# A change to a kernel

A Trainium2 kernel in raw Bass. Each change is traced through the code before it is run; then its result is given, and at the end why.

## The inputs

From the reference program:

~~~python
D_MODEL = 1024
BATCH = 1
SEQ = 512
DEPTH = 1
D_MIX = D_MODEL
ATTN_HEAD_DIM = 64
ATTN_HEADS = (D_MIX // 2) // ATTN_HEAD_DIM
ATTN_KV_HEADS = 2
ATTN_WIDTH = ATTN_HEADS * ATTN_HEAD_DIM
ATTN_KV_WIDTH = ATTN_KV_HEADS * ATTN_HEAD_DIM
WINDOW = 128
BLOCK = 128
ROPE_THETA = 10000.0
GLA_HEADS = 4
GLA_WIDTH = D_MIX - ATTN_WIDTH
GLA_DV = GLA_WIDTH // GLA_HEADS
GLA_DK = GLA_DV // 2
GLA_QK_WIDTH = GLA_HEADS * GLA_DK
GLA_GATE_RANK = 16
GLA_GATE_TAU = 16.0
GLA_CHUNK = 64
D_FF = 2816
PLE_DIM = 256
EPS = 1e-6
IN_SIZES = (ATTN_WIDTH, ATTN_KV_WIDTH, ATTN_KV_WIDTH,
            GLA_QK_WIDTH, GLA_QK_WIDTH, GLA_WIDTH, GLA_GATE_RANK, GLA_WIDTH)
D_IN = sum(IN_SIZES)
DEPTH_2 = 2
CHUNK = 64
Q_BLOCK = 128
ROPE_THETA_2 = 500000.0
ROPE_FRACTION = 4
NORM_EPS = 1e-6
N_MIXERS = 2
DIFF_HEAD_DIM = 64
DIFF_HEADS = D_MODEL // (2 * DIFF_HEAD_DIM)
DIFF_V_DIM = 2 * DIFF_HEAD_DIM
DSA_HEAD_DIM = 64
DSA_HEADS = D_MODEL // DSA_HEAD_DIM
DSA_Q_RANK = D_MODEL // 4
def setup_inputs(seed=0):
    out = dict(first_inputs(seed))
    for name, value in second_inputs(seed + 1).items():
        if name != "x":
            out[name + "_2"] = value
    return out
def setup_inputs(seed=0):
    import zlib
    import numpy as np
    out = dict(_drawn_inputs(seed))
    spreads = {}
    factors = {'q_norm': 7.131,
     'k_norm': 6.378,
     'attn_sinks': 7.237,
     'gla_b_gate': 2.745,
     'ple_gate_norm': 4.716,
     'norm_mix_2': 2.681,
     'norm_mlp_2': 2.733,
     'diff_q_norm_2': 5.074,
     'diff_k_norm_2': 5.011,
     'diff_lam_k1_2': 6.801,
     'diff_subln_2': 4.07,
     'dsa_cq_norm_2': 7.723,
     'dsa_q_norm_2': 8.0,
     'dsa_k_norm_2': 8.0}
    for name, (base, spread) in spreads.items():
        noise = np.random.default_rng([zlib.crc32(name.encode()), seed]).standard_normal(out[name].shape)
        drawn = base * np.exp(spread * noise) if base else spread * noise
        out[name] = __import__('jax').numpy.asarray(drawn.astype(out[name].dtype))
    for name, factor in factors.items():
        out[name] = (out[name] * factor).astype(out[name].dtype)
    return out
~~~

## The kernel

This version passes the check below. Parts that the changes do not touch are left out, as marked.

~~~python
from contextlib import ExitStack
import math
import numpy as np
import concourse.bass as bass
from concourse import mybir
F32 = mybir.dt.float32
F32R = mybir.dt.float32r
BF16 = mybir.dt.bfloat16
I32 = mybir.dt.int32
U8 = mybir.dt.uint8
ALU = mybir.AluOpType
ACT = mybir.ActivationFunctionType
AX = mybir.AxisListType
P = 128
D = 1024
S = 512
KT = D // P
NT = S // P
BC = 256
EPS = 1e-6
BIG = 1e30
# ... lines 22 to 77 left out
    at, n = {}, 0
# ... lines 79 to 96 left out
def program(nc, io, out):
    at = plan()
    NB = at["end"]
    ctx = ExitStack()
    with ctx:
# ... lines 102 to 104 left out
        def sem(name):
            if name not in sems:
                sems[name] = ctx.enter_context(nc.semaphore(name))
            return sems[name]
        x_res = sb("x_res", [P, KT, S])
        w_raw = sb("w_raw", [P, 2, KT * BC])
        w_hi = sb("w_hi", [P, 2, KT * BC], F32R)
        w_lo = sb("w_lo", [P, 2, KT * BC], F32R)
# ... lines 113 to 115 left out
        KB = KT * S * 4
# ... lines 117 to 124 left out
        xg2_hi, xg2_lo, h2_hi, h2_lo, free_x2, free_h2 = h_hi, h_lo, xg_hi, xg_lo, free_h, free_x
        level = alias("level", [P, 8, P], U8, 2 * KB + 14 * S * 4)
        wgu = alias("wgu", [16, 256], F32, 2 * KB + 15 * S * 4)
        rstd = alias("rstd", [P, S], F32, 4 * KB)
# ... lines 129 to 131 left out
        buf_c = sb("buf_c", [P, 2, S])
# ... lines 133 to 146 left out
        kmask = nc.alloc_sbuf_tensor_at("kmask", [P, NT - 1, 2 * S], BF16, offset=arena_at + 8192 * 4)
# ... lines 148 to 174 left out
        PACK = {"dq": 0, "dk": 2, "qi": 4, "kx": 5, "sq": 6, "sk": 8}
# ... lines 176 to 181 left out
        def wait_lo(e, c, j=0):
            e.wait_ge(sem("lo_done"), 2 * j + (c + 1))
        def load(e, c, j, src, nk=KT, cols=BC):
            if c >= 2 or not isinstance(j, int):
                e.wait_ge(sem("lo_done"), 2 * j + (c - 1))
            dst = w_raw[:, c % 2, :].rearrange("p (k f) -> p k f", f=BC)[:, 0:nk, 0:cols]
            e.dma_start(dst, src).then_inc(sem(f"landed{c % 2}"), 16)
        def used(c):
            if c == at["dsa"] + 3:
                return 2 * 2 * BC
            return KT * BC
        def hi(e, c, j=0):
            if c >= NB:
                return
            e.wait_ge(sem(f"landed{c % 2}"), 16 * j + 16 * (c // 2 + 1))
            if c >= 2:
                e.wait_ge(sem("pe_blk"), 2 * j + (c - 1))
            n = used(c)
            e.activation(w_hi[:, c % 2, 0:n], w_raw[:, c % 2, 0:n], ACT.Copy).then_inc(sem("hi_done"), 1)
        def lo(e, c, j=0):
            if c >= NB:
                return
            e.wait_ge(sem("hi_done"), 2 * j + (c + 1))
            n = used(c)
            e.tensor_tensor(w_lo[:, c % 2, 0:n], w_raw[:, c % 2, 0:n], w_hi[:, c % 2, 0:n].bitcast(F32),
                            ALU.subtract).then_inc(sem("lo_done"), 1)
# ... lines 208 to 225 left out
        k2 = arena[:, 0:4096].rearrange("p (k t) -> p k t", t=S)
        v2 = arena[:, 4096:8192].rearrange("p (n f) -> p n f", n=NT)
        q2 = free_h2[:, 0:KT, :]
        qi = arena[:, 8192:10240].rearrange("p (k t) -> p k t", t=S)
        ki = arena[:, 10240:10752]
# ... lines 231 to 237 stand in the diff
        def bank0(h):
            return psum[:, 6 - 2 * h:8 - 2 * h, :]
        def heads8(v):
            return v.rearrange("p c (g k) -> p (c g) k", k=P)
        emb_sum, emb_rms, pos_row = sig[:, 0, :], sig[:, 1, :], sig[0:1, 2, :]
# ... lines 243 to 251 left out
        ql = [free_h[:, 15, :], buf_c[:, 0, :], buf_c[:, 1, :], free_x[:, 12, :], free_x[:, 15, :], cos_t[:, :],
# ... lines 253 to 264 left out
        first_mask, band_mask, chunk_mask = mask_bf[:, 0:512], mask_bf[:, 256:512], mask_bf[:, 512:640]
        widx = sm[:, 32:64].rearrange("p (n h) -> p n h", n=NT)
        no_sinks = sm[:, 88:96]
        top8 = sm[:, 80:88]
        GN = {
# ... lines 270 to 273 left out
            "dk": dict(tiles=[(k2[:, t, :], k2[:, t, :], t, gains[:, G_DK:G_DK + 1]) for t in range(KT)], sel=0,
                       pairs=[k2[:, 2 * i:2 * i + 2, :] for i in range(4)]),
            "kx": dict(tiles=[(kw, ki, 0, None)], pairs=[kw.unsqueeze(1)], sel=0),
            "sk": dict(tiles=[(k2[:, t, :], k2[:, t, :], t, gains[:, G_SK:G_SK + 1]) for t in range(KT)], sel=0,
                       pairs=[k2[:, 2 * i:2 * i + 2, :] for i in range(4)]),
# ... lines 279 to 286 left out
        def squares(name, i):
            if name == "sq":
                return GN[name]["pairs"][i]
            return (buf_a, buf_b, buf_c, sq)[i] if name == "sub" else sq
# ... lines 291 to 303 left out
        def _(sp):
# ... lines 305 to 309 left out
            def row(r, src):
# ... lines 311 to 391 left out
            def load_proj():
                c = at["proj"]
                sp.wait_ge(sem("lo_done"), c - 1)
                sp.dma_start(w_raw[:, c % 2, :].rearrange("p (k f) -> p k f", k=2),
                             rows(io["ple_w_proj"][0], 0, 2)).then_inc(sem(f"landed{c % 2}"), 16)
            ffn("ffn2", GROUPS1, io["ffn2_w_gate"][0], io["ffn2_w_up"][0], io["ffn2_w_down"][0], between=load_proj)
            plain("gate", io["ple_w_gate"][0], 4)
            def gather(r, name, z, i):
                if name == "sq":
                    sp.wait_ge(*((sem("up_copied"), 7) if i == 0 else (sem("evac"), at["dsa"] + 8)))
# ... lines 402 to 433 left out
            def load2(c, w, cols):
                sp.wait_ge(sem("lo_done"), c - 1)
                sp.dma_start(w_raw[:, c % 2, 0:2 * cols].rearrange("p (k f) -> p k f", k=2),
                             rows(w, 0, 2)).then_inc(sem(f"landed{c % 2}"), 16)
# ... lines 438 to 443 left out
            sp.wait_ge(sem("evac"), c + 4)
# ... lines 445 to 480 left out
        def _(pe):
# ... lines 482 to 487 left out
            def begin(c, j=0):
                wait_lo(pe, c, j)
                if c >= 2 or not isinstance(j, int):
                    pe.wait_ge(sem("evac"), 2 * j + (c - 1))
# ... lines 492 to 505 left out
            def tok_part(c, m, width, per_bank, after=None, a=(xg_hi, xg_lo), mid=None):
                for t in range(NT):
                    dst = two(c, m + t // per_bank)[:, (t % per_bank) * width:(t % per_bank + 1) * width]
                    ts = slice(t * P, (t + 1) * P)
# ... lines 510 to 621 left out
            pe.wait_ge(sem("evac"), c + 4)
# ... lines 623 to 677 left out
            pe.wait_ge(sem("evac"), c + 10)
# ... lines 679 to 837 left out
            def pairs_attention(name, dsa, early=False):
# ... lines 839 to 841 left out
                def scores(u):
# ... lines 843 to 846 left out
                    if dsa:
                        if g == 0:
                            pe.wait_ge(sem("kmask_done"), n)
                        if u < 2:
                            pe.wait_ge(sem("evac"), c + 11 + u)
# ... lines 852 to 904 left out
                if dsa:
# ... lines 906 to 913 left out
            pe.wait_ge(sem("evac"), c + 12)
# ... lines 915 to 924 left out
            c = at["dsa"]
            def dots(n, heads):
                for hh in heads:
                    u = 8 * (n - 1) + hh
                    if u == 0:
                        pe.wait_ge(*turned_back(PACK["qi"]))
                        pe.wait_ge(*turned_back(PACK["kx"]))
                        pe.wait_ge(sem("kswap"), 48)
                    if u >= 2:
                        pe.wait_ge(sem("dot_relu"), u - 1)
                    hs = slice(HD * (hh % 2), HD * (hh % 2) + HD)
                    mm(bank[6 + u % 2][:, 0:(n + 1) * P], qi[hs, hh // 2, n * P:(n + 1) * P],
                       ki[hs, 0:(n + 1) * P]).then_inc(sem("dots"), 1)
            def up(c, n_tiles, width, after=None):
                begin(c)
                pe.wait_ge(*use("cq", "_out", 2))
                for t in range(n_tiles):
                    if t >= 2:
                        pe.wait_ge(sem("up_copied"), (0 if n_tiles == 4 else 3) + t - 1)
                    for k in range(2):
                        wt = slice(k * width + t * P, k * width + (t + 1) * P)
                        last = mm3(pair_bank(c, t), (w_hi[:, c % 2, wt], w_lo[:, c % 2, wt]),
# ... lines 947 to 950 left out
            def widx_rows():
                pe.wait_ge(sem("evac"), c + 3)
# ... lines 953 to 955 left out
            def in_k1(k):
# ... lines 957 to 962 left out
                if k == 5:
                    gn_stat("sk", 0)
                if k == 6:
                    rope_turn(PACK["kx"])
            def in_k2(k):
                if k == 2:
# ... lines 969 to 984 stand in the diff
                if h == 0:
                    pe.wait_ge(*use("sk", "_nrm", 8))
                else:
                    pe.wait_ge(sem("rs_q"), 1)
                    pe.wait_ge(sem("rope_sin"), PACK["sk"] + 2)
                for cc in range(2):
                    mm(bank0(h)[:, cc, :].rearrange("p (g k) -> p g k", k=P), ident_bf[:],
                       chunk_mask.unsqueeze(1).to_broadcast([P, 4, P]), True, False)
                for g in range(4):
                    for cc in range(2):
                        hs = slice(HD * cc, HD * cc + HD)
                        last = mm(bank0(h)[:, cc, g * P:(g + 1) * P], q2[hs, 4 * h + g, 0:P], k2[hs, 4 * h + g, 0:P],
                                  False, g == 3)
                last.then_inc(sem("n0_s"), 1)
            def first_transposes(h):
                pe.wait_ge(sem("n0_prob"), h + 1)
                for g in range(4):
                    for cc in range(2):
                        part = slice(g * P, (g + 1) * P)
                        last = pe.transpose(bank0(h)[:, cc, part], p0[h][:, cc, part], ident[:])
                last.then_inc(sem("n0_t"), 1)
            def first_values(h):
                pe.wait_ge(sem("n0_ptc"), h + 1)
                pe.wait_ge(sem("evac"), c + 10 + 2 * h)
                for g in range(4):
                    for cc in range(2):
                        head, part = 2 * (4 * h + g) + cc, slice(g * P, (g + 1) * P)
                        last = mm(bank[6 + h][HD * cc:HD * cc + HD, part], v2[:, 0, head * HD:(head + 1) * HD],
                                  pt0[h][:, cc, part])
                last.then_inc(sem("n0_pv"), 1)
            def in_v(b, i):
                j = 8 * b + i
                if j in (0, 2, 4, 6):
                    gn_step("sk", j)
                    gn_step("sk", j + 1)
# ... lines 1020 to 1023 left out
                if j in (7, 9):
                    rope_turn(PACK["sk"] + (j - 7) // 2)
# ... lines 1026 to 1049 left out
            pe.wait_ge(sem("evac"), c + 12)
# ... lines 1051 to 1053 left out
            pe.wait_ge(sem("evac"), NB)
# ... lines 1055 to 1063 left out
        def _(act):
# ... lines 1065 to 1078 left out
            def ffn(name, groups, p, gated, p_next, between=None, before_down=None):
                stats(p)
                for g, tiles in enumerate(groups):
                    c, h0, s0 = at[name, g, "up"], hcount[0], scount[0]
                    hcount[0] += tiles // 2
                    def gated_pair(j, first=False):
                        if first:
                            hi(act, c + 2, j)
                        act.wait_ge(sem("evac"), 2 * j + (c + 1))
                        a(buf_c[:], buf_a[:], ACT.Silu).then_inc(sem("silu"), 1)
# ... lines 1089 to 1111 left out
                    for i in range(4):
                        if g == len(groups) - 1 and p_next is not None:
                            act.wait_ge(sem("evac"), c + i + 1)
# ... lines 1115 to 1170 left out
            for i in range(10):
                hi(act, c + 2 + i)
                if i < 3:
                    act.wait_ge(sem("evac"), c + i + 1)
                    gn_square("gq", i)
                if i == 4:
# ... lines 1177 to 1179 left out
                    a(buf_c[:], buf_c[:], ACT.Exp, scale=-1.0).then_inc(sem("gate_exp"), 1)
                    act.wait_ge(sem("gate_exp"), 1)
                    a(buf_c[:], buf_c[:], ACT.Ln, bias=one[:]).then_inc(sem("gate_ln"), 1)
# ... lines 1183 to 1224 left out
            act.wait_ge(sem("evac"), at["mix"] + 10)
# ... lines 1226 to 1234 left out
            def wout(name, p):
                c = at[name]
                for i in range(4):
                    act.wait_ge(sem("evac"), c + i + 1)
# ... lines 1239 to 1245 left out
            def embed(g):
                if g == 0:
                    c = at["proj"]
                    act.wait_ge(sem("ssq_done"), 21)
                    for t in range(KT):
# ... lines 1251 to 1257 left out
                        done = sem("emb_copied") if t < KT - 1 else sem("evac")
# ... lines 1259 to 1264 left out
            ffn("ffn2", GROUPS1, 2, True, 3, between=embed, before_down=p_split)
            stats(3)
            c = at["gate"]
            for i in range(4):
                act.wait_ge(sem("evac"), c + i + 1)
                a(sig[:, 2 * i:2 * i + 2, :], buf_a[:], ACT.Sigmoid).then_inc(sem("sig"), 1)
                hi(act, c + 2 + i)
# ... lines 1272 to 1276 left out
            for i in range(12):
                hi(act, c + 2 + i)
                if i < 8:
                    act.wait_ge(sem("evac"), c + i + 1)
# ... lines 1281 to 1283 left out
            def pairs_attention(name, dsa):
                units = MASK_UNITS if dsa else PAIR_UNITS
                def exp(u):
# ... lines 1287 to 1290 left out
                    for cc in range(2):
                        g, n = units[u]
                        last = a(free_x2[:, 2 * (u % 3) + cc, 0:w], bank[2 * ((u + dsa) % 2) + cc][:, 0:w], ACT.Exp,
                                 scale=rs_q[:, n, 2 * g + cc:2 * g + cc + 1] if dsa else 1.0,
                                 bias=sm[:, so + cc:so + cc + 1], accum_out=sm[:, so + 2 + cc:so + 3 + cc])
                    last.then_inc(use(name, "_exp")[0], 1)
                def ptc(u):
# ... lines 1298 to 1301 left out
                    if dsa:
# ... lines 1303 to 1306 left out
                def out_tile(g):
                    act.wait_ge(*use(name, "_pv", 4 * (g + 1)))
                    if dsa:
# ... lines 1310 to 1319 left out
                for u, (g, n) in enumerate(units):
                    ptc(u)
                    if u + 2 < len(units):
                        exp(u + 2)
                    if u % NT == 1 and u > NT:
# ... lines 1325 to 1331 stand in the diff
                out_tile(len(units) // NT - 1)
            pairs_attention("a2", False)
            gn_rms("sub")
            gn_split("sub", h2_hi)
            wout("wout2", 5)
            ffn("mlp0", GROUPS2, 5, False, 6)
            c = at["dsa"]
            stats(6)
            def relus(n, heads=range(8)):
                for hh in heads:
                    u, w = 8 * (n - 1) + hh, (n + 1) * P
                    act.wait_ge(sem("dots"), u + 1)
                    if u >= 2:
                        act.wait_ge(sem("dot_acc"), u - 1)
                    a(buf_c[:, u % 2, 0:w], bank[6 + u % 2][:, 0:w], ACT.Relu).then_inc(sem("dot_relu"), 1)
            def up_copies(b, n, dst, done=0, between=None):
                for t in range(n):
# ... lines 1349 to 1352 left out
                    a(dst[:, t, :], pair_bank(b, t), ACT.Copy).then_inc(sem("up_copied") if t < n - 1 else sem("evac"), 1)
                    if between:
                        between(t)
            def v_copies(b, f0):
# ... lines 1357 to 1360 left out
                last.then_inc(sem("evac"), 1)
            hi(act, c + 2)
            act.wait_ge(sem("evac"), c + 1)
            gn_square("cq", 0)
            gn_rms("cq")
            hi(act, c + 3)
            gn_split("cq", cq_hi)
            hi(act, c + 4)
            act.wait_ge(sem("evac"), c + 3)
            gn_square("kx", 0)
            up_copies(c + 3, 4, qi, between=lambda t: gn_rms("kx") if t == 2 else None)
            hi(act, c + 5)
            gn_square("sk", 0)
            hi(act, c + 6)
# ... lines 1375 to 1385 stand in the diff
                else:
                    act.wait_ge(sem("pe_blk"), c + 8)
                ins = a(sq_sq[:, t, :], pair_bank(c + 7, t), ACT.Square)
                if t % 2:
# ... lines 1390 to 1396 stand in the diff
                    act.wait_ge(sem("evac"), c + 7)
# ... lines 1398 to 1404 stand in the diff
                for cc in range(2):
                    for g in range(4):
                        i, part = 4 * cc + g, slice(g * P, (g + 1) * P)
                        head = 2 * (4 * h + g) + cc
                        last = a(p0[h][:, cc, part], bank0(h)[:, cc, part], ACT.Exp, scale=rs_q[:, 0, head:head + 1],
# ... lines 1410 to 1418 left out
            hi(act, c + 9)
            gn_rms("sq")
            v_copies(c + 8, 0)
            hi(act, c + 10)
            first_exp(0)
            v_copies(c + 9, BC)
            hi(act, c + 11)
# ... lines 1426 to 1430 left out
            hi(act, c + 12)
# ... lines 1432 to 1441 left out
        def _(dve):
            chain = [0]
            def link(ins):
                chain[0] += 1
                ins.then_inc(sem("dve_chain"), 1)
                dve.wait_ge(sem("dve_chain"), chain[0])
            def tt(o, x, y, op):
                return dve.tensor_tensor(o, x, y, op)
            def stt(o, x, s_, y, op0, op1):
                return dve.scalar_tensor_tensor(out=o, in0=x, scalar=s_, in1=y, op0=op0, op1=op1)
            def ts(o, x, s1, s2, op0, op1=None):
                if op1 is None:
                    return dve.tensor_scalar(o, x, s1, None, op0)
                return dve.tensor_scalar(o, x, s1, s2, op0, op1)
            def fin(p, t):
                dve.wait_ge(sem("xg_hi_done"), 8 * p + t + 1)
                stt(xg(p)[1][:, t, :], x_res[:, t, :], ngain(p, t), xg(p)[0][:, t, :].bitcast(F32),
                    ALU.mult, ALU.subtract).then_inc(sem("xg_done"), 1)
            def stats(p):
                dve.wait_ge(sem("rms"), p + 1)
                link(dve.reciprocal(rstd[:], rstd[:]))
                if p in (1, 4, 6):
                    link(dve.reciprocal(rstd_tok[:], rstd_tok[:]))
            def evac_scaled(c, dst, j=0, ms=(0, 1)):
                dve.wait_ge(sem("pe_blk"), 2 * j + (c + 1))
                for m in ms:
                    last = tt(dst[:, m, :], two(c, m), rstd[:], ALU.mult)
                last.then_inc(sem("evac"), 1)
            def evac_tok(c, dst, f0):
# ... lines 1471 to 1474 left out
                last.then_inc(sem("evac"), 1)
            def residual(c, i, scale, p_next):
# ... lines 1477 to 1480 left out
                last.then_inc(sem("evac"), 1)
# ... lines 1482 to 1486 left out
            def ffn(name, groups, p, gated, scale, p_next, between=None, before_down=None):
                hid_hi, hid_lo = hidden(p)
                stats(p)
                for g, tiles in enumerate(groups):
                    c, h0, s0 = at[name, g, "up"], hcount[0], scount[0]
                    hcount[0] += tiles // 2
                    def gated_pair(j, first=False):
# ... lines 1494 to 1496 left out
                        dve.wait_ge(sem("evac"), 2 * j + (c + 2))
                        dve.wait_ge(sem("silu"), j + (s0 + 1))
                        tt(buf_d[:], buf_b[:], buf_c[:], ALU.mult).then_inc(sem("hmul"), 1)
                        dve.wait_ge(sem("h_hi_done"), j + (h0 + 1))
                        tt(hid_lo[:, bass.ds(2 * j, 2), :], buf_d[:], hid_hi[:, bass.ds(2 * j, 2), :].bitcast(F32),
                           ALU.subtract).then_inc(sem("h_done"), 1)
                        lo(dve, c + 3, j)
                    def square_pair(j, first=False):
                        if first:
                            lo(dve, c + 2, j)
                        for s_ in range(2):
                            evac_scaled(c + s_, buf_b, j)
                            dve.wait_ge(sem("evac"), 2 * j + (c + s_ + 1))
                            stt(buf_d[:], buf_b[:], 0.0, buf_b[:], ALU.max, ALU.mult).then_inc(sem("hmul"), 1)
                            dve.wait_ge(sem("h_hi_done"), 2 * j + (h0 + s_ + 1))
                            ht = bass.ds(4 * j + 2 * s_, 2)
                            tt(hid_lo[:, ht, :], buf_d[:], hid_hi[:, ht, :].bitcast(F32),
                               ALU.subtract).then_inc(sem("h_done"), 1)
# ... lines 1515 to 1532 left out
            def gn_rsqrt(name):
                dve.wait_ge(*use(name, "_rms", 1))
                link(dve.reciprocal(rs_sq[:], rs_sq[:]))
                for n in range(NT):
                    last = dve.tensor_copy(rs_wide[0:16, n * P:(n + 1) * P], rs_sq[32 * n:32 * n + 16, :])
                link(last)
                link(dve.tensor_copy(rs_hi[:], rs_wide))
                tt(rs_lo[:], rs_wide, rs_hi[:].bitcast(F32), ALU.subtract).then_inc(use(name, "_rs")[0], 1)
# ... lines 1541 to 1549 left out
            def gq_out(i, o):
                dve.wait_ge(*use("gq", "_rot", i + 1))
                tt(buf_b[:, i % 2, :], bank[4 + i % 2], sin_t[:], ALU.mult).then_inc(use("gq", "_sin")[0], 1)
                dve.wait_ge(*use("gq", "_sin", i + 1))
                dve.wait_ge(*use("gq", "_cos", i + 1))
                tt(o, buf_b[:, i % 2, :], buf_c[:, i % 2, :], ALU.add).then_inc(use("gq", "_out")[0], 1)
# ... lines 1556 to 1563 left out
            def rope(r):
# ... lines 1565 to 1567 left out
                tt(buf_b[:, r % 2, :], bank[5], sin_t[:], ALU.mult).then_inc(sem("rope_sin"), 1)
                dve.wait_ge(sem("rope_sin"), r + 1)
                dve.wait_ge(sem("rope_cos"), r + 1)
                tt(buf_b[:, r % 2, :], buf_b[:, r % 2, :], buf_a[:, r % 2, :], ALU.add).then_inc(sem("rope_sum"), 1)
            def gn_split(name, dhi, dlo, rsqrt=True):
# ... lines 1573 to 1576 left out
                for i, (z, o, idx, g) in enumerate(tiles):
# ... lines 1578 to 1582 left out
                    tt(dlo[:, o, :], scaled(name, i), dhi[:, o, :].bitcast(F32), ALU.subtract).then_inc(use(name, "_out")[0], 1)
# ... lines 1584 to 1587 left out
            def angles(k):
# ... lines 1589 to 1594 left out
                for _ in range(3):
                    part = few_bits(left)
# ... lines 1597 to 1601 left out
                ts(cos_t[:], cos_t[:], -1.0, math.pi / 2, ALU.mult, ALU.add).then_inc(sem("angles"), 1)
            def setup(g):
# ... lines 1604 to 1615 left out
                ts(sm[0:8, 66:74], ident[0:8, 0:8], gains[0:8, G_SINK:G_SINK + 1], None, ALU.mult).then_inc(sem("lam_prod"), 1)
# ... lines 1617 to 1648 left out
            last.then_inc(sem("evac"), 1)
            lo(dve, c + 4)
            dve.wait_ge(sem("pe_blk"), c + 4)
            tt(glr, two(c + 3, 0)[0:16, :], rstd[0:16, :], ALU.mult).then_inc(sem("evac"), 1)
# ... lines 1653 to 1663 left out
            stt(buf_c[:], buf_a[:], -1.0, buf_a[:], ALU.mult, ALU.max).then_inc(sem("gate_abs"), 1)
# ... lines 1665 to 1678 left out
            def gla_args(l):
# ... lines 1680 to 1682 left out
                tt(odd(ql[l], l), b[:, :, 1, :], ref, ALU.subtract).then_inc(sem("gla_d"), 1)
            def gla_keys(l):
                dve.wait_ge(sem("gla_e"), (2, 4, 5, 8, 9, 10, 11)[FORMED.index(l)])
                ke = blocks(flat(kl[l]), l)[:, :, 0, :]
                tt(ke, ke, blocks(flat(gk), l)[:, :, 0, :], ALU.mult).then_inc(sem("gla_k"), 1)
# ... lines 1688 to 1704 left out
            tt(gkx.rearrange("p m (t s) -> p (m t) s", s=P), c4.rearrange("p m t s -> p (m t) s")[:, :, P - 1:P].to_broadcast([P, 2 * NT, P]),
               c4.rearrange("p m t s -> p (m t) s"), ALU.subtract).then_inc(sem("gla_d"), 1)
# ... lines 1707 to 1716 left out
            tt(gkx, gkx, gk, ALU.mult).then_inc(sem("gla_kx"), 1)
            def a1_max(h):
# ... lines 1719 to 1726 left out
                tt(sm[:, so + 12:so + 16].rearrange("p (a b) -> p a b", b=2), low, sink, ALU.subtract).then_inc(sem("a1_m"), 1)
            def a1_norm(h):
# ... lines 1729 to 1733 left out
                tt(pv, pv, sm[:, so + 8:so + 12].unsqueeze(2).to_broadcast([P, 4, 2 * P]), ALU.mult).then_inc(sem("a1_prob"), 1)
            def a1_lo(t):
                dve.wait_ge(sem("a1_hi"), t + 1)
                tt(h_lo[:, t, :], bank[6 + t % 2], h_hi[:, t, :].bitcast(F32), ALU.subtract).then_inc(sem("a1_out"), 1)
# ... lines 1738 to 1785 left out
            for h in range(4):
# ... lines 1787 to 1789 left out
                stt(gla_o[:, h, :], bank[4 + h], gains[:, G_GLA:G_GLA + 1], gog[:, h, :], ALU.mult, ALU.mult).then_inc(sem("gla_oc"), 1)
# ... lines 1791 to 1795 left out
            def p_split():
                dve.wait_ge(sem("p_hi"), 1)
                dve.tensor_tensor(p_lo[:], psum[:, 6:8, :], p_hi[:].bitcast(F32), ALU.subtract).then_inc(sem("p_lo"), 1)
# ... lines 1799 to 1813 left out
            for i in range(4):
# ... lines 1815 to 1818 left out
                for t in (2 * i, 2 * i + 1):
                    tt(x_res[:, t, :], x_res[:, t, :], emb[:, t, :], ALU.add).then_inc(sem("ple_x"), 1)
# ... lines 1821 to 1838 left out
            gn_rsqrt("dk")
            for i in range(4):
                evac_tok(c + 8 + i, v2, i * BC)
                lo(dve, c + 10 + i)
# ... lines 1843 to 1846 left out
            def pairs_attention(name, dsa, between=None, early=False):
                units = MASK_UNITS if dsa else PAIR_UNITS
                def smax(u):
                    g, n = units[u]
                    w, so, b = (n + 1) * P, 8 * (u % 4), 2 * ((u + dsa) % 2)
                    dve.wait_ge(*use(name, "_s", u + 1))
                    ins = dve.tensor_reduce(sm[:, so:so + 2], psum[:, b:b + 2, 0:w], AX.X, ALU.max, negate=True)
                    if dsa:
                        link(ins)
                        ins = tt(sm[:, so:so + 2], sm[:, so:so + 2], rs_q[:, n, 2 * g:2 * g + 2], ALU.mult)
                    ins.then_inc(use(name, "_m")[0], 1)
                def norm(u):
                    w, so = (units[u][1] + 1) * P, 8 * (u % 4)
                    dve.wait_ge(*use(name, "_exp", u + 1))
                    link(dve.reciprocal(sm[:, so + 4:so + 6], sm[:, so + 2:so + 4]))
                    p0, p1 = (free_x2[:, 2 * (u % 3) + cc, 0:w] for cc in range(2))
                    if dsa:
                        ts(p0, p0, sm[:, so + 4:so + 5], None, ALU.mult)
                        ts(p1, p1, sm[:, so + 5:so + 6], None, ALU.mult).then_inc(use(name, "_prob")[0], 1)
                    else:
                        d = free_x2[:, 6 + u % 2, 0:w]
                        ts(p0, p0, sm[:, so + 4:so + 5], None, ALU.mult)
                        link(tt(sm[:, so + 5:so + 6], sm[:, so + 5:so + 6], gcol[:, 4:5], ALU.mult))
                        if u >= 2:
                            dve.wait_ge(*use(name, "_t", u - 1))
                        stt(d, p1, sm[:, so + 5:so + 6], p0, ALU.mult, ALU.add).then_inc(use(name, "_prob")[0], 1)
                def out_tile(g):
                    dve.wait_ge(*use(name, "_hi", g + 1))
                    n, g0 = 1 + g // 2, 4 * (g % 2)
                    part = slice(n * P, (n + 1) * P)
                    tt(h2_lo[:, g0:g0 + 4, part], bank[6 + g % 2].rearrange("p (a q) -> p a q", q=P),
                       h2_hi[:, g0:g0 + 4, part].bitcast(F32), ALU.subtract).then_inc(use(name, "_oc")[0], 1)
# ... lines 1879 to 1881 left out
                if not dsa:
                    smax(0)
                smax(1)
                for u, (g, n) in enumerate(units):
# ... lines 1886 to 1888 left out
                    if dsa and u % NT == 1 and u > NT:
                        out_tile(u // NT - 1)
                    if between:
                        between(u)
                if dsa:
                    out_tile(len(units) // NT - 1)
            pairs_attention("a2", False)
            gn_split("sub", h2_hi, h2_lo)
            for i in range(4):
                residual(at["wout2"], i, 1.0, 5)
            ffn("mlp0", GROUPS2, 5, False, 1.0, 6)
# ... lines 1900 to 1923 stand in the diff
                    dve.max(top8, sc).then_inc(sem("top8"), 1)
                    dve.wait_ge(sem("top8"), turn)
# ... lines 1926 to 1932 stand in the diff
            evac_scaled(c + 1, k2[:, 0:2, :])
            gn_rsqrt("cq")
            lo(dve, c + 3)
            gn_split("cq", cq_hi, cq_lo, rsqrt=False)
            evac_scaled(c + 2, kw.unsqueeze(1), ms=(0,))
            lo(dve, c + 4)
            gn_rsqrt("kx")
            lo(dve, c + 5)
            gn_scale("kx", 0)
            dve.wait_ge(sem("widx_t"), 1)
            dve.tensor_scalar(widx, bank[7].rearrange("p (n f) -> p n f", f=P)[:, :, HD:HD + 8],
                              (8 ** -0.5) * (HD ** -0.5), None, ALU.mult).then_inc(sem("widx_read"), 1)
            rope(PACK["qi"])
            rope(PACK["kx"])
# ... lines 1947 to 1971 stand in the diff
            gn_scale("sk", 3)
            rope(PACK["sq"] + 1)
            gn_scale("sk", 4)
            gn_scale("sk", 5)
            take(2, 1)
            gn_scale("sk", 6)
            gn_scale("sk", 7)
            take(2, 1)
            rope(PACK["sk"])
            take(2, 1)
# ... lines 1982 to 1989 stand in the diff
                    dve.wait_ge(sem("rs_q"), 1)
                m = sm0[:, 3 * h, :]
                link(dve.tensor_reduce(m, heads8(bank0(h)), AX.X, ALU.max, negate=True))
                rs = rs_q[:, 0, 8 * h:8 * h + 8].rearrange("p (g c) -> p c g", c=2)
                m = m.rearrange("p (c g) -> p c g", c=2)
                tt(m, m, rs, ALU.mult).then_inc(sem("n0_m"), 1)
            def first_norm(h):
                dve.wait_ge(sem("n0_exp"), h + 1)
                r = sm0[:, 3 * h + 2, :]
                link(dve.reciprocal(r, sm0[:, 3 * h + 1, :]))
                tt(heads8(p0[h]), heads8(p0[h]), r.unsqueeze(2).to_broadcast([P, 8, P]), ALU.mult).then_inc(sem("n0_prob"), 1)
            def first_lo(h):
                dve.wait_ge(sem("n0_hi"), h + 1)
                tt(h2_lo[:, 4 * h:4 * h + 4, 0:P], bank[6 + h].rearrange("p (a q) -> p a q", q=P),
                   h2_hi[:, 4 * h:4 * h + 4, 0:P].bitcast(F32), ALU.subtract).then_inc(sem("n0_oc"), 1)
            first_max(0)
# ... lines 2006 to 2033 stand in the diff
            for u in range(0, 2 * NT, 2):
                dve.wait_ge(sem("y_tr"), u + 1)
                if u:
                    dve.wait_ge(sem("y_copied"), u)
# ... lines 2038 to 2040 left out
        def _(pool):
            def add_squares(ready, done, r0, d0, dst):
                for t in range(1, KT):
                    pool.wait_ge(sem(ready), r0 + t + 1)
                    if t == 1:
                        ins = pool.tensor_tensor(dst, sq[:, 0, :], sq[:, 1, :], ALU.add)
                    else:
                        pool.wait_ge(sem(done), d0 + t - 1)
                        ins = pool.tensor_tensor(dst, dst, sq[:, t % 2, :], ALU.add)
# ... lines 2050 to 2052 left out
            def gq_cos():
                for i in range(5):
# ... lines 2055 to 2057 left out
                    pool.tensor_tensor(buf_c[:, i % 2, :], buf_a[:, i % 2, :], cos_t[:], ALU.mult).then_inc(use("gq", "_cos")[0], 1)
# ... lines 2059 to 2084 left out
            fin(4)
            pool.wait_ge(sem("tables"), 2)
            for r in range(4):
                pack_cos(r)
            fin(5)
# ... lines 2090 to 2095 stand in the diff
          "ffn2_w_down", "ple_gate_norm", "ple_w_gate", "ple_w_proj", "ple_norm", "positions_2", "norm_mix_2",
          "norm_mlp_2", "mlp_w1_2", "mlp_w2_2", "diff_w_in_2", "diff_q_norm_2", "diff_k_norm_2", "diff_lam_q1_2",
          "diff_lam_k1_2", "diff_lam_q2_2", "diff_lam_k2_2", "diff_subln_2", "diff_w_out_2", "dsa_w_in_2",
          "dsa_cq_norm_2", "dsa_w_uq_2", "dsa_w_uq_idx_2", "dsa_q_norm_2", "dsa_k_norm_2", "dsa_w_out_2"]
def kernel(**inputs):
# ... lines 2101 to 2112 left out
~~~

## The check

Each version is built for the chip and then run in the instruction-level simulator with its race detector on. The run must end, and the outputs must be finite and agree with the reference within bounds. A version can fail by a data race, a semaphore race, a deadlock, NaN or inf, wrong values, a read of memory that it has not written, or a refusal by the build. The simulator fills memory that was never written with NaN and refuses most reads of bytes that still belong to an earlier tile. The race detector takes semaphore waits and drains, with what follows from them, as order. Queue order serves between TensorE's matmuls and transposes, except in the row-tile case below; on another engine it does not order a compute instruction's write after an earlier compute instruction's read, whatever the distance. It also counts as data races, when nothing orders them, two engines on one PSUM bank and 32-partition quadrant, reads included; two matmuls from different row tiles of one tiling mode into one bank and quadrant; and two Pool instructions in which different Q7 cores both read or both write the same 16 partitions, the cores being counted from each operand's start partition. A wait on an engine's compute instruction covers its earlier compute instructions. Most reads of SBUF or PSUM bytes last written under another tensor's name are refused, padding included.

## Change 1, to the kernel above

~~~diff
--- before.py
+++ after.py
@@ -231,7 +231,7 @@
         cq_hi, cq_lo = h2_lo[:, 0:2, :], h2_lo[:, 2:4, :]
         cq = free_h2[:, 0:2, :]
         kw = free_h2[:, 2, :]
-        index_score = [None, free_h2[:, 13, :], free_h2[:, 12, :], rstd[:]]
+        index_score = [None, free_h2[:, 13, :], free_h2[:, 12, :], free_h2[:, 14:16, 256:512]]
         p0 = [b[:, :, :] for b in (buf_c, buf_d)]
         pt0 = [b[:, :, :] for b in (buf_a, buf_b)]
         sq_sq = v2.rearrange("p n f -> p (n f)").rearrange("p (k t) -> p k t", t=S)
@@ -969,16 +969,19 @@
                     pe.wait_ge(sem("widx_read"), 1)
                 if 2 <= k < 6:
                     dots(1, (2 * k - 4, 2 * k - 3))
-                if k == 6:
+                if k == 4:
                     gn_stat("sk", 1)
+                if k >= 6:
+                    dots(2, (2 * k - 12, 2 * k - 11))
             def in_k3(k):
-                if 1 <= k < 5:
-                    dots(2, (2 * k - 2, 2 * k - 1))
+                if k < 2:
+                    dots(2, (2 * k + 4, 2 * k + 5))
+                elif k < 6:
+                    dots(3, (2 * k - 4, 2 * k - 3))
                 if k == 6:
                     gn_stat("sk", 2)
             def in_uq(t):
-                dots(3, (t,))
-                if t == 3:
+                if t == 2:
                     gn_stat("sk", 3)
             def first_scores(h):
                 pe.wait_ge(*turned_back(PACK["sk"] + h))
@@ -1325,7 +1328,7 @@
                         out_tile(u // NT - 1)
                     if dsa and u == 0:
                         first_out(1)
-                    if dsa and u == 3:
+                    if dsa and u == 6:
                         hi(act, at["dsa"] + 13)
                 if not dsa:
                     sqrt_table()
@@ -1375,11 +1378,11 @@
             act.wait_ge(sem("evac"), c + 5)
             gn_square("sk", 1)
             relus(1)
-            hi(act, c + 7)
-            relus(2, (0, 1))
+            relus(2)
             act.wait_ge(sem("evac"), c + 6)
             gn_square("sk", 2)
-            relus(2, range(2, 8))
+            hi(act, c + 7)
+            relus(3)
             def uq_tile(t):
                 if t < KT - 1:
                     act.wait_ge(sem("up_mm"), 3 + t + 1)
@@ -1390,7 +1393,6 @@
                     ins.then_inc(sem("q_sq"), 1)
                 ins = a(q2[:, t, :], pair_bank(c + 7, t), ACT.Copy, scale=gcol[:, 2:3])
                 ins.then_inc(sem("up_copied") if t < KT - 1 else sem("evac"), 1)
-                relus(3, (t,))
             for t in range(KT):
                 uq_tile(t)
                 if t == 1:
@@ -1398,7 +1400,7 @@
                     gn_square("sk", 3)
                 if t == 3:
                     hi(act, c + 8)
-                if t == 5:
+                if t == 4:
                     gn_rms("sk")
             def first_exp(h):
                 act.wait_ge(sem("n0_m"), h + 1)
@@ -1900,24 +1902,29 @@
             c = at["dsa"]
             rs_clear()
             stats(6)
+            def halves(n, v):
+                return v.rearrange("p (a k) -> p a k", a=2) if n == 3 else v
+            def score_row(n):
+                row = index_score[n]
+                return (row, row[:, 1, P:2 * P]) if n == 3 else (row[:, 0:(n + 1) * P], row[:, n * P:(n + 1) * P])
             def index_sum(n, between=None):
                 w = (n + 1) * P
-                sc = index_score[n][:, 0:w]
+                sc, last = score_row(n)
                 for hh in range(8):
                     u = 8 * (n - 1) + hh
                     dve.wait_ge(sem("dot_relu"), u + 1)
                     if hh == 0:
-                        ts(sc, buf_c[:, u % 2, 0:w], widx[:, n, 0:1], None, ALU.mult).then_inc(sem("dot_acc"), 1)
+                        ts(sc, halves(n, buf_c[:, u % 2, 0:w]), widx[:, n, 0:1], None, ALU.mult).then_inc(sem("dot_acc"), 1)
                     else:
                         dve.wait_ge(sem("dot_acc"), u)
-                        stt(sc, buf_c[:, u % 2, 0:w], widx[:, n, hh:hh + 1], sc, ALU.mult, ALU.add).then_inc(sem("dot_acc"), 1)
+                        stt(sc, halves(n, buf_c[:, u % 2, 0:w]), widx[:, n, hh:hh + 1], sc, ALU.mult, ALU.add).then_inc(sem("dot_acc"), 1)
                     if between:
                         between(hh)
                 dve.wait_ge(sem("dot_acc"), 8 * n)
-                link(tt(sc[:, n * P:], sc[:, n * P:], chunk_mask, ALU.add))
+                link(tt(last, last, chunk_mask, ALU.add))
             took = {1: 0, 2: 0, 3: 0}
             def take(n, rounds):
-                sc = index_score[n][:, 0:(n + 1) * P]
+                sc = score_row(n)[0]
                 for j in range(took[n], min(took[n] + rounds, TOPK // 8)):
                     took[n] = j + 1
                     turn = (n - 1) * (TOPK // 8) + j + 1
@@ -1926,7 +1933,7 @@
                     dve.match_replace(sc, top8, sc, -3e38).then_inc(sem("taken"), 1)
                     dve.wait_ge(sem("taken"), turn)
             def mask(n):
-                ts(kmask[:, n - 1, 0:(n + 1) * P], index_score[n][:, 0:(n + 1) * P], -2e38, -BIG, ALU.is_gt,
+                ts(halves(n, kmask[:, n - 1, 0:(n + 1) * P]), score_row(n)[0], -2e38, -BIG, ALU.is_gt,
                    ALU.mult).then_inc(sem("kmask_done"), 1)
             evac_scaled(c, cq)
             lo(dve, c + 2)
@@ -1947,25 +1954,29 @@
             evac_scaled(c + 4, k2[:, 2:4, :])
             lo(dve, c + 6)
             index_sum(1)
+            def in_sum2(hh):
+                if hh == 1:
+                    take(1, 1)
+                if hh == 3:
+                    take(1, 1)
+                    evac_scaled(c + 5, k2[:, 4:6, :])
+            index_sum(2, between=in_sum2)
+            def in_sum3(hh):
+                if hh in (0, 1, 5):
+                    take(1, 1)
+                if hh == 3:
+                    lo(dve, c + 7)
+            index_sum(3, between=in_sum3)
             take(1, 2)
-            evac_scaled(c + 5, k2[:, 4:6, :])
-            lo(dve, c + 7)
-            index_sum(2, between=lambda hh: take(1, 1) if hh in (3, 5) else None)
-            take(1, 3)
             evac_scaled(c + 6, k2[:, 6:8, :])
-            dve.wait_ge(sem("evac"), c + 7)
-            def in_sum3(hh):
-                if hh in (1, 2, 3, 5, 6):
-                    take(1, 1)
-                if hh == 4:
-                    lo(dve, c + 8)
-                if hh == 6:
-                    gn_rsqrt("sk")
-            index_sum(3, between=in_sum3)
+            take(1, 4)
+            lo(dve, c + 8)
+            take(1, 2)
+            gn_rsqrt("sk")
+            take(1, 16)
+            mask(1)
             gn_scale("sk", 0)
             gn_scale("sk", 1)
-            take(1, 16)
-            mask(1)
             lo(dve, c + 9)
             rope(PACK["sq"])
             gn_scale("sk", 2)
@@ -1982,8 +1993,7 @@
             rope(PACK["sk"] + 1)
             dve.wait_ge(sem("rs_t"), 1)
             dve.reciprocal(rs_q[:], bank[4][:, P:2 * P].rearrange("p (n r) -> p n r", r=32)[:, :, 0:16]).then_inc(sem("rs_q"), 1)
-            lo(dve, c + 10)
-            take(2, 1)
+            take(2, 2)
             def first_max(h):
                 dve.wait_ge(sem("n0_s"), h + 1)
                 if h == 0:
@@ -2006,28 +2016,25 @@
             take(2, 2)
             first_norm(0)
             first_max(1)
-            take(2, 2)
-            lo(dve, c + 11)
-            take(2, 1)
+            take(2, 4)
             first_norm(1)
             first_lo(0)
             take(2, 16)
             mask(2)
-            lo(dve, c + 12)
+            take(3, 3)
             pairs_attention("a3", True, early=True)
-            take(3, 2)
+            take(3, 4)
             def top(u):
-                if u == 0:
+                if u == 1:
                     dve.wait_ge(sem("kmask_done"), 2)
                     first_lo(1)
-                if u == 3:
-                    lo(dve, c + 13)
-                elif u <= 13:
-                    take(3, 2 if u == 13 else 1)
+                if u >= 3:
+                    take(3, 1)
                 if u == 13:
                     take(3, 16)
                     mask(3)
             pairs_attention("a3", True, between=top)
+            dve.wait_ge(sem(f"landed{(c + 15) % 2}"), 16 * ((c + 15) // 2 + 1))
             for i in range(4):
                 residual(at["wout3"], i, 1.0, 7)
             ffn("mlp1", GROUPS2, 7, False, 1.0, None)
@@ -2090,6 +2097,17 @@
             fin(6)
             for r in range(4, 10):
                 pack_cos(r)
+            def lo_parts(c):
+                pool.wait_ge(sem("hi_done"), c + 1)
+                pool.wait_ge(sem("lo_done"), c)
+                pool.wait_ge(sem(f"landed{(c + 1) % 2}"), 16 * ((c + 1) // 2 + 1))
+                for q in range(4):
+                    part = slice(q * S, (q + 1) * S)
+                    last = pool.tensor_tensor(w_lo[:, c % 2, part], w_raw[:, c % 2, part], w_hi[:, c % 2, part].bitcast(F32),
+                                              ALU.subtract)
+                last.then_inc(sem("lo_done"), 1)
+            for b in range(10, 14):
+                lo_parts(at["dsa"] + b)
             fin(7)
 INPUTS = ["x", "p", "ffn1_norm", "ffn1_w_gate", "ffn1_w_up", "ffn1_w_down", "mix_norm", "w_in", "q_norm", "k_norm",
           "attn_sinks", "gla_w_gate_up", "gla_b_gate", "gla_out_norm", "w_out", "ffn2_norm", "ffn2_w_gate", "ffn2_w_up",
~~~

### Trace

1. Hunks in order.
 - `index_score[3]` moves from `rstd[:]` to `free_h2[:, 14:16, 256:512]`, two pieces of 256.
 - PE hooks: `dots(2)` starts at `in_k2` k=6, `dots(3)` runs in `in_k3`, and `gn_stat("sk", 1)` and `("sk", 3)` move.
 - ACT: `hi(c+13)` moves to u==6; `relus(2)` whole, then `hi(c+7)` and `relus(3)`; `gn_rms("sk")` after tile 4.
 - DVE: `halves`, `score_row`, new interleave of `take`, `evac_scaled(c+5)`, `evac_scaled(c+6)`, `lo(c+7)`, `lo(c+8)`; `lo(c+10)` to `lo(c+13)` removed; `first_lo(1)` at u==1; a wait on `landed` before `residual`.
 - Pool: `lo_parts` for blocks c+10 to c+13, before `fin(7)`.

2. Shapes of the new row. The row is [P,2,256], 512 elements. `halves(3, buf_c[:, u % 2, 0:512])` gives [P,2,256], as does kmask[:, 2, 0:512]. The old tail `sc[:, 384:512]` becomes `row[:, 1, 128:256]`, the same elements, [P,128] like `chunk_mask`. `dve.max` and `match_replace` now take a three-dimensional SBUF pattern, partitions from dim 0 and unit inner step. The Trainium skill states no two-dimensional limit for them; nothing printed refuses it.

3. Who else owns those bytes? `h2_hi, h2_lo` are `xg_hi, xg_lo`, and `free_h2` is `free_x`. The index rows at tiles 12 and 13 are thus h2_lo tiles 4 and 5, if the view covers hi then lo; its definition is left out. Tiles 14 and 15 are then h2_lo 6 and 7. Printed writers of those:
 - `first_lo(1)`: tiles 4:8, columns 0:128. Disjoint.
 - `out_tile(1)` at u=9: n=1, columns 128:256. Disjoint.
 - `out_tile(2)` at u=13: tiles 0:4. Disjoint.
 - `out_tile(3)` at u=17: n=2, tiles 4:8, columns 256:384. Overlaps.
 - `out_tile(5)` at the end: columns 384:512. Overlaps.

4. Is `out_tile(3)` ordered after `mask(3)`'s read? DVE queue order does not serve for a write after a read. `mask(3)` runs at u==13 and increments `kmask_done`. PE waits `kmask_done` 3 before the first n=3 unit, u=16 when the units run eight per row block, as n = 1 + g//2 in `out_tile` implies. The DVE must pass a wait on `_s` 17 (`smax(16)`) and on `_exp` for later units before `out_tile(3)`. The exact loop lines are left out, but `smax` of unit 17 cannot be later than `norm(17)`. The overlap closes through `pe.wait_ge(sem("kmask_done"), n)`. The first `ts` of row 3 follows mlp0, whose last PE blocks the DVE has already waited for in `residual`.

5. Why the old wait on `evac` c+7 could go: it guarded `rstd` against being overwritten as a score row. `evac_scaled(c + 6)` now runs after `index_sum(3)` and reads an intact `rstd`. Correct.

6. Deadlock among PE, ACT, DVE in block c+5. PE k=2..5 issues u=0..7, k=6,7 issue u=8..11. u=11 waits `dot_relu` 10; relu 9 waits `dot_acc` 8, given by `index_sum(1)`. DVE in sum 2 at hh=3 needs `dot_relu` 12: relu 11 needs dots 12 (issued in k=7) and `dot_acc` 10. Then `evac_scaled(c+5)` waits `pe_blk` c+6, and PE has no further hook in that block. `gn_stat("sk", 1)` at k=4 needs `gn_square("sk", 1)`, which ACT does before `relus(1)`. Closed.

7. Block c+6. `begin` needs `lo_done` c+7 (`lo(c+6)`, before sum 1) and `evac` c+5. k=0,1 issue u=12..15; u=15 waits `dot_relu` 14, relu 13 needs `dot_acc` 12, done at hh=3. ACT finishes relu 15 with `dot_acc` 14 (hh=5), passes `evac` c+6, squares sk 2, and `hi(c+7)` needs `pe_blk` c+6. PE u=18 waits relu 16, which follows that `hi`. PE u=23 waits `dot_relu` 22, relu 21 needs `dot_acc` 20, which sum 3 hh=3 gives before its `lo(c+7)`; that `lo` waits an `hi` already issued. `gn_stat("sk", 2)` at k=6 finds its square done. No cycle.

8. Block c+7. `lo(c+7)` is in, `evac` c+6 is in. PE t=2 waits `up_copied` 4. `gn_stat("sk", 3)` at t=2 needs ACT's square after `uq_tile(1)`, which waits `evac` c+7 from `evac_scaled(c+6)`; DVE has no dependence on uq before that. `gn_rms("sk")` after tile 4 comes after that stat. `lo(c+8)` needs `hi(c+8)` at t==3. DVE's `gn_rsqrt("sk")` follows. `evac` c+7 (DVE) precedes c+8 (ACT) by ACT's wait at t==1. Closed.

9. kmask sits at arena element 8192, over `qi` (8192:10240). `mask(1)` comes after `index_sum(3)`, whose last step waits `dot_relu` 24, so all 24 dots have read `qi`. Closed.

10. Selection counts. `turn` needs all of row 1 before row 2 before row 3. Row 1 ends with `take(1, 16)`, then row 2 with `take(2, 16)`, then `take(3, 3)`, 4, one per u from 3, and `take(3, 16)`. The order holds provided `TOPK // 8` is at most about 16, as the old code's `take(n, 16)` also assumed.

11. Pool: legal operands? Both inputs and the output are SBUF, four parts of 512 make 2048 = KT*BC, and all start at partition 0, so each Q7 core keeps its own partitions. The last part carries the increment, and a wait on it covers the earlier ones. w_lo of the slot was last read by PE block c-2: `hi` waited `pe_blk` c-1, and Pool waits `hi_done`. w_raw is reloaded only after `lo_done`.

12. Could `lo_done` count wrongly with two engines? Pool waits `lo_done` c before its own increment, so c+10 (DVE) precedes c+11 (Pool). Going back, `residual` leads to `lo(c+14)` on DVE; plain `hi_done` would not order it after Pool's c+14. The new DVE wait on `landed` of c+15 does, since that load waits `lo_done` c+14. Pool's increment to c+11 comes only after c+10 is reached, so it cannot satisfy PE's `begin(c+9)` wait for c+10 early.

13. Pool deadlock? `lo_parts(c+10)` follows `pack_cos(9)`; the removed DVE `lo(c+10)` also followed `rope(PACK["sk"] + 1)`, which waits `rope_cos`. The wait on `landed` c+11 needs the SP load, gated by `lo_done` c+10. Block 13 needs `hi(c+13)` at ACT u==6 (`pe_blk` c+12 is past) and the load of c+14, gated by c+13. The SP order of these loads is left out; the printed waits form no cycle. `fin(7)` belongs to the later residual.

14. `first_lo(1)` at u==1 needs `n0_hi` 2 from ACT at u==0, after exp(2), which needs `smax(2)` at DVE u=0. Bank 7 is first needed by attention at group 1, unit 4. The PE wait for it is left out.

15. Weighing: nothing printed fails. The riskiest new access is row 3 in h2_lo tiles 6 and 7, closed by disjoint columns until `kmask_done` 3 gates u=16. Residual risks are the unseen users of free_h2 14 and 15, the SP load order, and the three-dimensional `max`. The forecast is a pass.

Verdict before the run: it passes the check (chance of passing: 78 in 100).

### Result

The version passed the check. It also gave the right result on a Trainium2 chip.

## Why change 1 passed

A near version produced NaN or inf:

~~~text
NonfiniteError: dt.float32@arena_set+3072:[[10752, 128], [1, 1024]]_acted has 8192 nonfinite elements, 6.25%
~~~

From that version to this one (the hunks that bear on the fault; 2 others are left out):

~~~diff
--- before.py
+++ after.py
@@ -232,5 +232,5 @@
         cq = free_h2[:, 0:2, :]
         kw = free_h2[:, 2, :]
-        index_score = [None, free_h2[:, 13, :], free_h2[:, 12, :], rstd[:]]
+        index_score = [None, free_h2[:, 13, :], free_h2[:, 12, :], free_h2[:, 14:16, 256:512]]
         p0 = [b[:, :, :] for b in (buf_c, buf_d)]
         pt0 = [b[:, :, :] for b in (buf_a, buf_b)]
@@ -1962,5 +1967,4 @@
                 if hh == 3:
                     lo(dve, c + 7)
-            dve.wait_ge(sem("evac"), c + 6)
             index_sum(3, between=in_sum3)
             take(1, 2)
~~~

The easiest break was the life of `rstd`. `index_sum(3, between=in_sum3)` now runs before `evac_scaled(c + 6, k2[:, 6:8, :])`, and `evac_scaled` multiplies each PSUM tile by `rstd[:]`. The passing version keeps row 3 in `free_h2[:, 14:16, 256:512]`, so `rstd` still holds the reciprocal RMS.

The near version had `rstd[:]` as `index_score[3]`. Its `dve.wait_ge(sem("evac"), c + 6)` covered the scaling only up to block c+5, and block c+6 was scaled later by score values. The last 128 columns had received `chunk_mask`. The size of the masked entries is not printed where that mask is filled; `BIG = 1e30` makes about -1e30 likely. The squares of such products overflow fp32.

The message fits. Offset 3072 is 6 x 512, so the operand is `k2[:, 6:8, :]`, the input pair of `gn_square("sk", 3)`; `_acted` points to ScalarE. Of 131072 elements 8192 are nonfinite, which is 2 tiles x 64 partitions x 64 columns, the masked quarter of a 128 x 128 chunk mask with chunks of 64. That ACT instruction is the likely reporter.

The deciding rule comes from the code: a buffer may take new data only after its last reader.

The trace in hindsight. The forecast was right. Step 5 decided it: `evac_scaled(c + 6)` follows `index_sum(3)` and finds `rstd` intact. Steps 3 and 4 covered the new home of the row.

Step 10 is false in "provided `TOPK // 8` is at most about 16". The rounds add up: row 1 asks for 2 + 3 + 2 + 4 + 2 + 16 = 29, and row 3 for 3 + 4 + 11 + 16 = 34, so the printed calls allow far more.

Step 3 rested on the unprinted `free_h2` view, step 13 on the unprinted SP load order, and step 14 on the unprinted PE wait for bank 7. The pass settles these for the simulator, and also that it accepts the three-dimensional `max` operand.

To carry over. When work that fills a reused buffer is moved ahead of other blocks, list every later reader of the buffer's old contents, here each `evac_scaled` that multiplies by `rstd`, and check that any guarding wait counts the last of them.
